# A change to a kernel

A Trainium2 kernel in Tile for eight cores. Each change is traced through the code before it is run; then its result is given, and at the end why.

## The inputs

From the reference program:

~~~python
D_MODEL = 1024
BATCH = 1
SEQ = 2048
DEPTH = 2
N_MIXERS = 2
N_GDN_LAYERS = (DEPTH + N_MIXERS - 1) // N_MIXERS
N_GLA_LAYERS = DEPTH // N_MIXERS
CHUNK = 64
CONV_K = 4
GDN_HEADS = 8
GDN_DK = 128
GDN_DV = 256
GDN_KEY = GDN_HEADS * GDN_DK
GDN_VAL = GDN_HEADS * GDN_DV
GDN_QKV = 2 * GDN_KEY + GDN_VAL
GDN_IN = GDN_QKV + GDN_VAL + 2 * GDN_HEADS
GLA_HEADS = 4
GLA_DK = 128
GLA_DV = 256
GLA_KEY = GLA_HEADS * GLA_DK
GLA_VAL = GLA_HEADS * GLA_DV
GLA_RANK = 16
GLA_GATE_NORM = 16.0
GLA_IN = 2 * GLA_KEY + 2 * GLA_VAL + GLA_RANK
DEEP_ALPHA = (2.0 * DEPTH) ** 0.25
DEEP_BETA = (8.0 * DEPTH) ** -0.25
LN_EPS = 1e-5
RMS_EPS = 1e-6
L2_EPS = 1e-6
kernel_name = "hybrid_gdn_gla_deepnorm"
_drawn_inputs = setup_float32
def setup_float32(seed: int = 0) -> dict:
    key = jax.random.key(0)
    ks = jax.random.split(key, 16)
    f32 = jnp.float32
    def nrm(k, shape, s):
        return jax.random.normal(k, shape, f32) * s
    NA, NB, D = N_GDN_LAYERS, N_GLA_LAYERS, D_MODEL
    x = nrm(ks[0], (BATCH, SEQ, D), 1.0)
    gdn_col = jnp.concatenate([jnp.ones((2 * GDN_KEY,), f32), jnp.full((GDN_VAL,), DEEP_BETA, f32),
                               jnp.ones((GDN_VAL + 2 * GDN_HEADS,), f32)])
    gdn_w_in = nrm(ks[1], (NA, D, GDN_IN), D ** -0.5) * gdn_col
    gdn_conv_w = nrm(ks[2], (NA, CONV_K, GDN_QKV), CONV_K ** -0.5)
    gdn_a_log = jnp.log(jax.random.uniform(ks[3], (NA, GDN_HEADS), f32, 1.0, 16.0))
    dt = jnp.exp(jax.random.uniform(ks[4], (NA, GDN_HEADS), f32, math.log(1e-3), math.log(1e-1)))
    gdn_dt_bias = dt + jnp.log(-jnp.expm1(-dt))
    gdn_norm_w = 1.0 + nrm(ks[5], (NA, GDN_DV), 0.02)
    gdn_w_out = nrm(ks[6], (NA, GDN_VAL, D), (GDN_VAL ** -0.5) * DEEP_BETA)
    gla_col = jnp.concatenate([jnp.ones((2 * GLA_KEY,), f32), jnp.full((GLA_VAL,), DEEP_BETA, f32),
                               jnp.ones((GLA_VAL + GLA_RANK,), f32)])
    gla_w_in = nrm(ks[7], (NB, D, GLA_IN), D ** -0.5) * gla_col
    gla_w_gk_up = nrm(ks[8], (NB, GLA_RANK, GLA_KEY), GLA_RANK ** -0.5)
    gla_b_gk = nrm(ks[9], (NB, GLA_KEY), 0.1)
    gla_norm_w = 1.0 + nrm(ks[10], (NB, GLA_DV), 0.02)
    gla_w_out = nrm(ks[11], (NB, GLA_VAL, D), (GLA_VAL ** -0.5) * DEEP_BETA)
    ln_g = 1.0 + nrm(ks[12], (DEPTH, D), 0.02)
    ln_b = nrm(ks[13], (DEPTH, D), 0.02)
    return {"x": x, "gdn_w_in": gdn_w_in, "gdn_conv_w": gdn_conv_w, "gdn_a_log": gdn_a_log,
            "gdn_dt_bias": gdn_dt_bias, "gdn_norm_w": gdn_norm_w, "gdn_w_out": gdn_w_out,
            "gla_w_in": gla_w_in, "gla_w_gk_up": gla_w_gk_up, "gla_b_gk": gla_b_gk,
            "gla_norm_w": gla_norm_w, "gla_w_out": gla_w_out, "ln_g": ln_g, "ln_b": ln_b}
def setup_float32(seed=0):
    import zlib
    import numpy as np
    out = dict(_drawn_inputs(seed))
    spreads = {}
    factors = {'gdn_norm_w': 8.0, 'gla_b_gk': 6.168, 'gla_norm_w': 8.0}
    for name, (base, spread) in spreads.items():
        noise = np.random.default_rng([zlib.crc32(name.encode()), seed]).standard_normal(out[name].shape)
        drawn = base * np.exp(spread * noise) if base else spread * noise
        out[name] = __import__('jax').numpy.asarray(drawn.astype(out[name].dtype))
    for name, factor in factors.items():
        out[name] = (out[name] * factor).astype(out[name].dtype)
    return out
def setup_inputs():
    return {k: jnp.asarray(v).astype(jnp.bfloat16) for k, v in setup_float32(0).items()}
~~~

## The kernel

This version passes the check below. Parts that the changes do not touch are left out, as marked.

~~~python
import numpy as np
import ml_dtypes
import concourse.bass as bass
import concourse.tile as tile
from concourse import mybir
from concourse.kernels.custom_comms.mesh import (
    tile_mesh_allgather_device,
    tile_mesh_alltoall_device,
)
from concourse.libnrt import PhysicalAddress, get_dma_mask_from_physical, logical_to_physical_core_id
BF = mybir.dt.bfloat16
F32 = mybir.dt.float32
F16 = mybir.dt.float16
U8 = mybir.dt.uint8
U16 = mybir.dt.uint16
AF = mybir.ActivationFunctionType
OP = mybir.AluOpType
ALPHA = 4.0 ** 0.25
GROUPS = [list(range(8))]
def input_shard_spec():
    return {}
def _consts():
# ... lines 23 to 48 left out
def kernel(tc, ins, outs):
    nc = tc.nc
    pid = nc.partition_id()
    ident, upper, lowst, masks, rm = _consts()
    bf = ml_dtypes.bfloat16
    consts = {
        "ident": nc.inline_tensor(ident.astype(bf), name="c_ident"),
        "cum": nc.inline_tensor(
            np.stack([upper, lowst, np.ones((128, 128), np.float32)], 1).astype(np.float16), name="c_cum"),
        "mask": nc.inline_tensor(masks, name="c_mask"),
        "rm": nc.inline_tensor(rm.astype(np.float16), name="c_rm"),
    }
    with (
        tc.sbuf_pool(name="wpool", bufs=1) as wp,
        tc.sbuf_pool(name="big", bufs=1) as big,
        tc.psum_pool(name="psA", bufs=3) as psA,
        tc.psum_pool(name="psR", bufs=2) as psR,
        tc.psum_pool(name="psS", bufs=1) as psS,
    ):
        run(tc, nc, ins, outs[0], pid, consts, wp, big, psA, psR, psS)
def gather_to_rank0(tc, dst, src):
    def route(logical, node):
        first = logical - logical % 8
        home = logical_to_physical_core_id(first, node, trn_type="TRN2")
        mine = logical_to_physical_core_id(logical, node, trn_type="TRN2")
        return PhysicalAddress.from_phys(home), get_dma_mask_from_physical(mine, home)
    with tc.collective(replica_groups=GROUPS, shared_outs=[dst[:]], sems=2) as cc:
        recv, passed = cc.sems
        inc = cc.remote_sem_update_broadcast(passed).ins.remote_sem_inc()
        for arm in tc.SwitchCoreId([mybir.EngineType.Pool], n=256):
            first = arm.logical - arm.logical % 8
            pa, mask = route(arm.logical, arm.node_id_4)
            total = sum(bin(route(first + i, arm.node_id_4)[1]).count("1") for i in range(8))
            cc.remote_dma(dst[:, arm.logical % 8, :], src[:], remote_sem=recv, pid=pa.pnc, routing_id=pa.rid,
                          dma_engine_mask=mask)
            if arm.logical == first:
                cc.wait_inc(recv, total, acquire=[dst[:]])
        cc.wait_inc(passed, inc, acquire=[dst[:]])
def bcast(ap, n):
    return ap.unsqueeze(1).to_broadcast([ap.shape[0], n, ap.shape[1]])
def merge(*lists):
    for l in lists:
        for u in l:
            u()
def run(tc, nc, ins, out, pid, consts, wp, big, psA, psR, psS):
    x = ins["x"]
    idb = wp.tile([128, 128], BF, name="idb")
    cum = wp.tile([128, 3, 128], F16, name="cum")
    msk = wp.tile([128, 15, 128], U16, name="msk")
    cols = wp.tile([128, 18], F32, name="cols")
    xTh = [big.tile([128, 8, 1024], BF, name=f"xT{t}", offset=16384 * t) for t in range(2)]
    w0 = big.tile([128, 8, 768], BF, name="w0", offset=32768)
    og = [None, None]
    l1 = Layer1(tc, nc, ins, out, pid, consts, wp, big, psA, psR, psS, idb, msk)
    def xs(k, a, b):
        return xTh[a // 1024][:, k, a % 1024:(b - 1) % 1024 + 1]
    win = ins["gdn_w_in"]
    conv = ins["gdn_conv_w"]
    with (
        tc.sbuf_pool(name="l0", bufs=1) as p0,
        tc.sbuf_pool(name="l0b", bufs=2) as p2,
        tc.sbuf_pool(name="l0c", bufs=3) as p3,
        tc.sbuf_pool(name="l0d", bufs=4) as p4,
        tc.sbuf_pool(name="l0e", bufs=8) as p8,
    ):
        wab = p0.tile([128, 8, 16], BF, name="wab")
        rows = p0.tile([18, 128], BF, name="rows")
        ab = p0.tile([128, 2, 8], BF, name="ab")
        EM = p0.tile([128, 16, 128], BF, name="EM")
        EB = p0.tile([128, 16, 128], BF, name="EB")
        dg = p0.tile([128, 16, 128], BF, name="dg")
        def xload(b):
            nc.sync.dma_start_transpose(out=xTh[b // 4][:, :, (b % 4) * 256:(b % 4 + 1) * 256], in_=x[0, b * 256:(b + 1) * 256, :])
        def wl(q, dst, src, n):
            q.dma_start(out=w0[:, :, dst:dst + n],
                        in_=win[0, :, bass.ds(src + pid * n, n)].rearrange("(k p) f -> p k f", p=128))
# ... lines 125 to 145 left out
        ones = p0.tile([128, 1], BF, name="ones")
        nc.vector.memset(ones[:], 1.0)
        S32 = p0.tile([128, 256], F32, name="S32")
        nc.vector.memset(S32[:], 0.0)
        half = p0.tile([128, 8], F32, name="half")
        nhalf = p0.tile([128, 8], F32, name="nhalf")
        nc.vector.memset(half[:], 0.5)
        nc.vector.memset(nhalf[:], -0.5)
        warm = p0.tile([128, 1], F32, name="warm")
        nc.gpsimd.tensor_tensor(out=warm[:], in0=half[:, 0:1], in1=half[:, 0:1], op=OP.pow)
        Ybuf = [p0.tile([128, 2, 128], BF, name=f"Y{j}") for j in range(3)]
# ... lines 157 to 159 left out
        def taps():
            ps = psA.tile([128, 18], F32, name="A")
            nc.tensor.matmul(ps[:], lhsT=rows[:], rhs=idb[0:18, 0:18], start=True, stop=True)
            nc.vector.tensor_copy(out=cols[:], in_=ps[:])
            for i in range(16):
                nc.vector.tensor_scalar(out=dg[:, i, :], in0=idb[:], scalar1=cols[:, i:i + 1], scalar2=None, op0=OP.mult)
        pv_ = nc.vector.partition_id()
        abf = p0.tile([128, 2, 8], F32, name="abf")
        ab1 = p0.tile([128, 2, 1], F32, name="ab1")
        ea = p0.tile([128, 1], F32, name="ea")
# ... lines 170 to 172 left out
        beta = p0.tile([128, 16], F32, name="beta")
        neg = p0.tile([128, 16], F32, name="neg")
        eg = p0.tile([128, 3, 16], F32, name="eg")
        gg = p0.tile([128, 16], F32, name="gg")
        g16 = p0.tile([128, 16], F16, name="g16")
        def gates(c0, c1):
            m = c1 - c0
            sl = slice(c0, c1)
            return [lambda: gates_a(c0, m, sl), lambda: gates_b(m, sl)] + [
                lambda b=b: gates_c(b) for b in range(c0, c1, 4)]
        def gates_a(c0, m, sl):
            lg = psA.tile([128, m, 16], F32, name="A")
# ... lines 185 to 188 left out
            lga = p0.tile([128, 12, 16], F32, name="lga")
            nc.vector.tensor_copy(out=lga[:, 0:m, :], in_=lg[:])
            bl = p2.tile([128, 12], F32, name="bl")
            zl = p2.tile([128, 12], F32, name="zl")
            az = p2.tile([128, 12], F32, name="az")
# ... lines 194 to 206 left out
        def gates_b(m, sl):
            gps = psA.tile([128, 3, m], F32, name="A")
            for j in range(3):
                nc.tensor.matmul(gps[:, j, :], lhsT=cum[:, j, :], rhs=g16[:, sl], start=True, stop=True)
            nc.scalar.activation(out=eg[:, :, sl], in_=gps[:], func=AF.Exp)
            nc.vector.tensor_scalar(out=neg[:, sl], in0=eg[:, 0, sl], scalar1=-1.0, scalar2=None, op0=OP.mult)
        def gates_c(b):
            gm = p2.tile([128, 4, 128], F16, name="gm")
# ... lines 215 to 217 left out
            pe = psA.tile([128, 4, 128], F32, name="A")
# ... lines 219 to 224 left out
            pb = psA.tile([128, 4, 128], F32, name="A")
# ... lines 226 to 230 left out
        def stage_p(b):
# ... lines 232 to 234 left out
            def start():
                d["pT"] = p2.tile([128, 4, 259], BF, name="pT")
                if b == 0:
                    nc.gpsimd.memset(d["pT"][:, :, 0:3], 0.0)
                else:
                    nc.gpsimd.tensor_copy(out=d["pT"][:, :, 0:3], in_=st[b - 1]["pT"][:, :, 256:259])
            def proj(f):
                def go():
                    if f == 2:
                        start()
                    pp = psA.tile([128, 2, 256], F32, name="A")
                    for i in range(2):
                        for k in range(8):
                            nc.tensor.matmul(pp[:, i, :], lhsT=w0[:, k, (f + i) * 128:(f + i + 1) * 128],
                                             rhs=xs(k, t0, t0 + 256), start=(k == 0), stop=(k == 7))
                    nc.scalar.activation(out=d["pT"][:, f:f + 2, 3:259], in_=pp[:], func=AF.Copy)
                return go
            def conv_kq():
                kq = d["kq"] = p2.tile([128, 2, 2, 128], BF, name="kq")
                pc = psA.tile([128, 2, 2, 128], F32, name="A")
                for f in range(2):
                    for j in range(4):
                        nc.tensor.matmul(pc[:, f, :, :], lhsT=dg[:, 4 * f + j, :], rhs=d["pT"][:, f, j:j + 256],
                                         start=(j == 0), stop=(j == 3))
                for f in range(2):
                    nc.scalar.activation(out=kq[:, :, 1 - f, :], in_=pc[:, f, :, :], func=AF.Silu)
            def conv_v():
                pc = psA.tile([128, 2, 256], F32, name="A")
                for i in range(2):
                    for h in range(2):
                        for j in range(4):
                            nc.tensor.matmul(pc[:, i, h * 128:(h + 1) * 128],
                                             lhsT=d["pT"][:, 2 + h, i * 128 + j:i * 128 + j + 128],
                                             rhs=dg[:, 8 + 4 * h + j, :], start=(j == 0), stop=(j == 3))
                d["vt"] = p2.tile([128, 2, 256], BF, name="vt")
                nc.scalar.activation(out=d["vt"][:], in_=pc[:], func=AF.Silu)
            def norms():
                kq = d["kq"]
                sq = p0.tile([128, 2, 2, 128], BF, name="sq")
                nc.vector.tensor_tensor(out=sq[:], in0=kq[:], in1=kq[:], op=OP.mult)
                pn = psA.tile([128, 2, 2], F32, name="A")
# ... lines 276 to 278 left out
                ss = d["ss"] = p8.tile([128, 2, 2], F32, name="ss")
                nc.vector.tensor_scalar(out=ss[:], in0=pn[:], scalar1=1e-6, scalar2=None, op0=OP.add)
                irk = p2.tile([128, 2], F32, name="irk")
                nc.gpsimd.tensor_tensor(out=irk[:], in0=ss[:, 0, :], in1=half[:, 0:2], op=OP.pow)
                cc = d["cc"] = p3.tile([128, 2], F32, name="cc")
                nc.vector.reciprocal(out=cc[:], in_=ss[:, 0, :])
                nc.vector.tensor_tensor(out=cc[:], in0=cc[:], in1=beta[:, n0:n0 + 2], op=OP.mult)
                ncc = d["ncc"] = p3.tile([128, 2], F32, name="ncc")
                nc.vector.tensor_scalar(out=ncc[:], in0=cc[:], scalar1=-1.0, scalar2=None, op0=OP.mult)
                vp = d["vp"] = p3.tile([128, 2, 256], BF, name="vp")
                for i in range(2):
                    nc.gpsimd.tensor_scalar(out=vp[:, i, :], in0=d["vt"][:, i, :], scalar1=irk[:, i:i + 1], scalar2=None, op0=OP.mult)
            def scores():
                kq = d["kq"]
                pq = psA.tile([128, 2, 2, 128], F32, name="A")
                for i in range(2):
                    nc.tensor.matmul(pq[:, i, :, :], lhsT=kq[:, i, 0, :], rhs=kq[:, i, :, :], start=True, stop=True)
                NT = d["NT"] = p2.tile([128, 2, 128], BF, name="NT")
                for i in range(2):
                    nc.vector.scalar_tensor_tensor(out=NT[:, i, :], in0=pq[:, i, 0, :], scalar=d["ncc"][:, i:i + 1],
                                                   in1=EM[:, n0 + i, :], op0=OP.mult, op1=OP.mult)
                qk = d["qk"] = p3.tile([128, 2, 128], BF, name="qk")
                nc.vector.tensor_tensor(out=qk[:], in0=pq[:, :, 1, :], in1=EM[:, n0:n0 + 2, :], op=OP.mult)
            def ktok():
                kq = d["kq"]
                pk = psA.tile([128, 2, 128], F32, name="A")
                for i in range(2):
                    nc.tensor.matmul(pk[:, i, :], lhsT=kq[:, i, 0, :], rhs=idb[:], start=True, stop=True)
                kw = d["kw"] = p3.tile([128, 2, 128], BF, name="kw")
                kd = d["kd"] = p3.tile([128, 2, 128], BF, name="kd")
# ... lines 309 to 312 left out
                qd = d["qd"] = p3.tile([128, 2, 128], BF, name="qd")
                nc.gpsimd.tensor_tensor(out=qd[:], in0=kq[:, :, 1, :], in1=EB[:, n0:n0 + 2, :], op=OP.mult)
            return [proj(2), proj(0), conv_v, conv_kq, norms, scores, ktok]
        def stage_r(b):
            d = st[b]
            units = []
            def first():
                X = d["X"] = p2.tile([128, 2, 128], BF, name="X")
                XT = d["XT"] = p3.tile([128, 2, 128], BF, name="XT")
                nc.gpsimd.tensor_copy(out=X[:], in_=bcast(idb[:], 2))
                nc.gpsimd.tensor_copy(out=XT[:], in_=bcast(idb[:], 2))
                pr = psR.tile([128, 2, 128], F32, name="R")
                for i in range(2):
                    nc.tensor.matmul(pr[:, i, :], lhsT=d["NT"][:, i, :], rhs=idb[:], start=True, stop=True)
                nc.vector.copy_predicated(XT[:], bcast(msk[:, 7, :], 2), d["NT"][:])
                nc.vector.copy_predicated(X[:], bcast(msk[:, 0, :], 2), pr[:])
            def half_of(ap, s, side):
                return ap.rearrange("p c f -> p (c f)").rearrange("p (n two s) -> p n two s", two=2, s=s)[:, :, side, :]
            def level(l):
                s = 1 << l
                nb = 64 >> l
                def ystep():
                    X, NT = d["X"], d["NT"]
                    py = psR.tile([128, 2, nb, s], F32, name="R")
                    for i in range(2):
                        nc.tensor.matmul(py[:, i, :, :], lhsT=NT[:, i, :], rhs=half_of(X[:, i:i + 1, :], s, 0),
                                         start=True, stop=True)
                    Y = d["Y"] = Ybuf[yi[0] % 3]
                    yi[0] += 1
                    nc.scalar.activation(out=half_of(Y[:], s, 0), in_=py[:].rearrange("p c n s -> p (c n) s"), func=AF.Copy)
                def xstep():
                    X, XT, Y = d["X"], d["XT"], d["Y"]
                    pt = psR.tile([128, 2, 2, nb, s], F32, name="R")
                    if l < 6:
                        for i in range(2):
                            nc.tensor.matmul(pt[:, 0, i, :, :], lhsT=XT[:, i, :], rhs=half_of(Y[:, i:i + 1, :], s, 0),
                                             start=True, stop=True)
                    for i in range(2):
                        nc.tensor.matmul(pt[:, 1, i, :, :], lhsT=Y[:, i, :], rhs=half_of(XT[:, i:i + 1, :], s, 1),
                                         start=True, stop=True)
                    mk = lambda j, side: half_of(msk[:, j:j + 1, :], s, side)
                    for i in range(2):
                        if l < 6:
                            nc.vector.copy_predicated(half_of(X[:, i:i + 1, :], s, 0), mk(l, 0), pt[:, 0, i, :, :])
                        nc.vector.copy_predicated(half_of(XT[:, i:i + 1, :], s, 1), mk(7 + l, 1), pt[:, 1, i, :, :])
                return [ystep, xstep]
# ... lines 359 to 361 left out
            def wstep():
                pw = psR.tile([128, 2, 128], F32, name="R")
                for i in range(2):
                    nc.tensor.matmul(pw[:, i, :], lhsT=d["kw"][:, i, :], rhs=d["XT"][:, i, :], start=True, stop=True)
                wT = d["wT"] = p2.tile([128, 2, 128], BF, name="wT")
                nc.scalar.activation(out=wT[:], in_=pw[:], func=AF.Copy)
# ... lines 368 to 370 left out
        def stage_s(b):
            d = st[b]
            def start():
                d["osb"] = p4.tile([128, 2, 256], BF, name="osb")
                d["so"] = p8.tile([128, 2], F32, name="so")
            def chunk_a(i):
                def go():
                    if i == 0:
                        start()
                    n = 2 * b + i
                    pv = psS.tile([128, 256], F32, name="pv")
                    nc.tensor.matmul(pv[:], lhsT=d["XT"][:, i, :], rhs=d["vp"][:, i, :], start=True, stop=(n == 0))
                    if n > 0:
                        nc.tensor.matmul(pv[:], lhsT=d["wT"][:, i, :], rhs=Sb[0][:], start=False, stop=True)
                    z = d["z"] = p2.tile([128, 256], BF, name="z")
                    nc.vector.tensor_scalar(out=z[:], in0=pv[:], scalar1=d["cc"][:, i:i + 1], scalar2=None, op0=OP.mult)
                    po = d["po"] = psS.tile([128, 256], F32, name="po")
                    if n > 0:
                        nc.tensor.matmul(po[:], lhsT=d["qd"][:, i, :], rhs=Sb[0][:], start=True, stop=False)
                return go
            def chunk_b(i):
                def go():
                    n = 2 * b + i
                    z, po = d["z"], d["po"]
                    if n < 15:
                        pS = psS.tile([128, 256], F32, name="pS")
                        nc.tensor.matmul(pS[:], lhsT=d["kd"][:, i, :], rhs=z[:], start=True, stop=True)
                        Sn = p2.tile([128, 256], BF, name="Sn")
                        nc.vector.scalar_tensor_tensor(out=Sn[:], in0=S32[:], scalar=eg[:, 2, n:n + 1], in1=pS[:],
                                                       op0=OP.mult, op1=OP.add)
                        nc.vector.scalar_tensor_tensor(out=S32[:], in0=S32[:], scalar=eg[:, 2, n:n + 1], in1=pS[:],
                                                       op0=OP.mult, op1=OP.add)
                        Sb[0] = Sn
                    nc.tensor.matmul(po[:], lhsT=d["qk"][:, i, :], rhs=z[:], start=(n == 0), stop=True)
                    nc.scalar.activation(out=d["osb"][:, i, :], in_=po[:], func=AF.Copy)
                    junk = p0.tile([128, 256], BF, name="junk")
                    nc.scalar.activation(out=junk[:], in_=po[:], func=AF.Square, accum_out=d["so"][:, i:i + 1])
                return go
            def rstd():
                t1 = p2.tile([128, 2], F32, name="t1")
                t2 = d["t2"] = p8.tile([128, 2], F32, name="t2")
                nc.vector.tensor_scalar(out=t1[:], in0=d["ss"][:, 1, :], scalar1=128e-6, scalar2=None, op0=OP.mult)
                nc.vector.scalar_tensor_tensor(out=t1[:], in0=d["so"][:], scalar=1.0 / 256, in1=t1[:], op0=OP.mult, op1=OP.add)
                nc.gpsimd.tensor_tensor(out=t2[:], in0=t1[:], in1=nhalf[:, 0:2], op=OP.pow)
            return [chunk_a(0), chunk_b(0), chunk_a(1), chunk_b(1), rstd]
        def stage_f(b):
            d = st[b]
            t0 = b * 256
            def gate():
                pp = psA.tile([128, 2, 256], F32, name="A")
                for i in range(2):
                    for k in range(8):
                        nc.tensor.matmul(pp[:, i, :], lhsT=w0[:, k, (4 + i) * 128:(5 + i) * 128],
                                         rhs=xs(k, t0, t0 + 256), start=(k == 0), stop=(k == 7))
                sg = d["sg"] = p3.tile([128, 2, 256], BF, name="sg")
                nc.scalar.activation(out=sg[:], in_=pp[:], func=AF.Silu)
            def fin():
                if b % 4 == 0:
                    og[b // 4] = wp.tile([128, 8, 2, 128], BF, name="og")
                dr = p2.tile([128, 2, 128], BF, name="dr")
                po2 = psS.tile([128, 2, 2, 128], F32, name="po")
# ... lines 432 to 453 left out
        for i in range(1, 10):
# ... lines 455 to 471 left out
            if i == 5:
# ... lines 473 to 475 left out
                early = {6 + j: u[cut[j]:cut[j + 1]] for j in range(4)}
                rest = u[cut[4]:]
        u1 = l1.units(1, og[1])
        u1[0]()
        for f in rest:
            f()
        for f in u1[1:]:
            f()
EARLY = [0, 7, 14, 24, 34]
class Layer1:
    def __init__(self, tc, nc, ins, out, pid, consts, wp, big, psA, psR, psS, idb, msk):
        self.__dict__.update(locals())
        self.rot = 0
        w = lambda shape, dt, name: wp.tile(shape, dt, name=name)
        self.rmt = w([128, 9, 128], F16, "rmt")
        self.lnr = w([128, 4, 1024], BF, "lnr")
        self.nw1 = w([128, 256], BF, "nw1")
        self.gup = w([17, 512], BF, "gup")
        self.wgl = w([128, 8, 16], BF, "wgl")
        self.nhalf = w([128, 8], F32, "nhalf1")
        self.ones = w([128, 1], F16, "ones1")
        self.glT = w([17, 128], BF, "glT")
        self.AT = w([128, 4, 128], BF, "AT")
        self.carry = w([128, 128], F32, "carry")
        nc.vector.memset(self.nhalf[:], -0.5)
        nc.vector.memset(self.ones[:], 1.0)
        nc.vector.memset(self.glT[:], 1.0)
        nc.vector.memset(self.AT[:], 0.0)
        nc.vector.memset(self.carry[:], 0.0)
        g = ins["gla_w_in"]
        rows = lambda ap: ap.rearrange("(k p) f -> p k f", p=128)
        src = [
            rows(ins["gdn_w_out"][0, 0:1024, :]), rows(ins["gdn_w_out"][0, 1024:2048, :]),
            rows(g[0, :, 0:1024]), rows(g[0, :, 1024:2048]), rows(g[0, :, 2048:3072]),
            rows(ins["gla_w_out"][0, :, :]),
        ]
        self.src = src * 2
        self.blk = []
    def load(self):
        j = len(self.blk)
        if j < len(self.src):
            t = self.big.tile([128, 8, 1024], BF, name=f"wb{j}", offset=(45056, 61440, 77824, 0)[j % 4])
            self.nc.sync.dma_start(out=t[:], in_=self.src[j])
            self.blk.append(t)
    def load_consts(self):
        q, ins = self.nc.sync, self.ins
        for i in range(2):
            q.dma_start(out=self.lnr[:, 2 * i, :], in_=ins["ln_g"][i:i + 1, :].partition_broadcast(128))
            q.dma_start(out=self.lnr[:, 2 * i + 1, :], in_=ins["ln_b"][i:i + 1, :].partition_broadcast(128))
        q.dma_start(out=self.gup[0:16, :], in_=ins["gla_w_gk_up"][0, :, :])
        q.dma_start(out=self.gup[16:17, :], in_=ins["gla_b_gk"][0:1, :])
        q.dma_start(out=self.rmt[:], in_=self.consts["rm"][:, :, :])
        q.dma_start(out=self.nw1[:], in_=ins["gla_norm_w"][0:1, :].partition_broadcast(128))
        q.dma_start(out=self.wgl[:], in_=ins["gla_w_in"][0, :, 3072:3088].rearrange("(k p) f -> p k f", p=128))
    def load_first(self):
        for _ in range(3):
            self.load()
    def ps(self, shape, dt=F32):
        if self.wide:
            pool, name = [(self.psA, "A"), (self.psR, "R"), (self.psA, "A"), (self.psS, "pv"), (self.psA, "A"),
                          (self.psR, "R"), (self.psS, "po"), (self.psS, "pS")][self.rot % 8]
            self.rot += 1
            return pool.tile(shape, dt, name=name)
        return self.psA.tile(shape, dt, name="A")
    def norm_begin(self, r, c):
        if c == 0:
            self.st = self.wp.tile([128, 2, 6], F32, name="lnst")
        self.nc.vector.bn_stats(out=self.st[:, c, :], in_=r[:, c * 512:(c + 1) * 512])
    def norm_end(self, r, li, res):
        nc = self.nc
        mv = self.wp.tile([128, 2], F32, name="lnmv")
        rs = self.wp.tile([128, 2], F32, name="lnrs")
        nc.vector.bn_aggr(out=mv[:], in_=self.st[:])
        nc.vector.tensor_scalar(out=rs[:, 0:1], in0=mv[:, 1:2], scalar1=1e-5, scalar2=None, op0=OP.add)
        nc.gpsimd.tensor_tensor(out=rs[:, 1:2], in0=rs[:, 0:1], in1=self.nhalf[:, 0:1], op=OP.pow)
        for c in range(2):
            sl = slice(c * 512, (c + 1) * 512)
            nc.vector.scalar_tensor_tensor(out=r[:, sl], in0=r[:, sl], scalar=mv[:, 0:1], in1=self.lnr[:, 2 * li, sl],
                                           op0=OP.subtract, op1=OP.mult)
        for c in range(2):
            sl = slice(c * 512, (c + 1) * 512)
            nc.vector.scalar_tensor_tensor(out=res[:, sl], in0=r[:, sl], scalar=rs[:, 1:2],
                                           in1=self.lnr[:, 2 * li + 1, sl], op0=OP.mult, op1=OP.add)
    def units(self, t, og):
        tc, nc, ins, pid, wp, big, idb, msk = self.tc, self.nc, self.ins, self.pid, self.wp, self.big, self.idb, self.msk
        W = self.blk
        base = 6 * t
        d = {}
        mk = lambda shape, dt, name: wp.tile(shape, dt, name=name)
        ps = lambda shape, dt=F32: self.ps(shape, dt)
        def exchange():
            self.wide = t == 1
            d["ogr"] = mk([128, 8, 2, 128], BF, "ogr")
            tile_mesh_alltoall_device(tc, d["ogr"][:].rearrange("p r h c -> p r (h c)"),
                                      og[:].rearrange("p r h c -> p r (h c)"), replica_groups=GROUPS)
        def outproj(half, c):
            def go():
                if half == 0 and c == 0:
                    d["xres"] = mk([128, 1024], BF, "xres")
                    nc.sync.dma_start(out=d["xres"][:], in_=ins["x"][0, bass.ds(pid * 128 + t * 1024, 128), :])
                if half == 0:
                    d["py", c] = ps([128, 512])
                py = d["py", c]
                for k in range(half * 8, half * 8 + 8):
                    nc.tensor.matmul(py[:], lhsT=d["ogr"][:, k // 2, k % 2, :],
                                     rhs=W[base + half][:, k % 8, c * 512:(c + 1) * 512], start=(k == 0), stop=(k == 15))
                if half == 1:
                    if c == 0:
                        d["r"] = mk([128, 1024], F32, "r")
                    nc.vector.scalar_tensor_tensor(out=d["r"][:, c * 512:(c + 1) * 512],
                                                   in0=d["xres"][:, c * 512:(c + 1) * 512],
                                                   scalar=ALPHA, in1=py[:], op0=OP.mult, op1=OP.add)
                    self.norm_begin(d["r"], c)
                if c == 1:
                    self.load()
            return go
        def ln1():
            d["x1"] = mk([128, 1024], BF, "x1")
            self.norm_end(d["r"], 0, d["x1"])
        def tr1():
            d["x1T"] = mk([128, 8, 128], BF, "x1T")
            for c in range(2):
                pt = ps([128, 4, 128], BF)
                for k in range(4):
                    nc.tensor.transpose(pt[:, k, :], d["x1"][:, (4 * c + k) * 128:(4 * c + k + 1) * 128], idb[:])
                if c == 0:
                    nc.scalar.activation(out=d["x1T"][:, 0:4, :], in_=pt[:], func=AF.Copy)
                else:
                    nc.vector.tensor_copy(out=d["x1T"][:, 4:8, :], in_=pt[:])
        def low():
            pl = ps([16, 128])
            for k in range(8):
                nc.tensor.matmul(pl[:], lhsT=self.wgl[:, k, :], rhs=d["x1T"][:, k, :], start=(k == 0), stop=(k == 7))
            nc.vector.tensor_copy(out=self.glT[0:16, :], in_=pl[:])
        def gk():
            pz = ps([128, 512])
            nc.tensor.matmul(pz[:], lhsT=self.glT[:], rhs=self.gup[:], start=True, stop=True)
            zz = mk([128, 1024], F32, "r")
            z, az = zz[:, 0:512], zz[:, 512:1024]
            nc.scalar.activation(out=az, in_=pz[:], func=AF.Abs)
            nc.vector.tensor_copy(out=z, in_=pz[:])
            nc.scalar.activation(out=az, in_=az, func=AF.Exp, scale=-1.0)
            nc.scalar.activation(out=az, in_=az, func=AF.Ln, bias=1.0)
            nc.vector.scalar_tensor_tensor(out=az, in0=z, scalar=0.0, in1=az, op0=OP.min, op1=OP.subtract)
            d["g16"] = mk([128, 512], F16, "g161")
            nc.vector.tensor_scalar(out=d["g16"][:], in0=az, scalar1=-60000.0, scalar2=None, op0=OP.max)
        def feat(name, off):
            def go():
                pp = ps([128, 4, 128])
                for f in range(4):
                    c0 = off + f * 128
                    for k in range(8):
                        nc.tensor.matmul(pp[:, f, :], lhsT=W[base + 2][:, k, c0:c0 + 128], rhs=d["x1T"][:, k, :],
                                         start=(k == 0), stop=(k == 7))
                d[name] = mk([128, 4, 128], BF, name)
                nc.scalar.activation(out=d[name][:], in_=pp[:], func=AF.Copy)
                if name == "qT":
                    self.load()
            return go
        def tok(name, blk, c):
            def go():
                if c == 0:
                    d[name] = mk([128, 1024], BF, name)
                pp = ps([128, 512])
                for k in range(8):
                    nc.tensor.matmul(pp[:], lhsT=d["x1T"][:, k, :], rhs=W[base + blk][:, k, c * 512:(c + 1) * 512],
                                     start=(k == 0), stop=(k == 7))
                o = d[name][:, c * 512:(c + 1) * 512]
                if blk == 3:
                    nc.scalar.activation(out=o, in_=pp[:], func=AF.Copy)
                else:
                    nc.scalar.activation(out=o, in_=pp[:], func=AF.Silu)
                    o2 = o.rearrange("p (h e) -> p h e", e=256)
                    nc.vector.tensor_tensor(out=o2, in0=o2, in1=bcast(self.nw1[:], 2), op=OP.mult)
                if c == 1:
                    self.load()
            return go
        def decay(a, e, hs):
            def go():
                if "E1" not in d:
                    d["E1"] = mk([128, 9, 512], BF, "E1")
                for h in hs:
                    pe = ps([128, 4, 128])
                    nc.tensor.matmul(pe[:, 0:e - a, :], lhsT=d["g16"][:, h * 128:(h + 1) * 128], rhs=self.rmt[:, a:e, :],
                                     start=True, stop=True)
                    nc.scalar.activation(out=d["E1"][:, a:e, h * 128:(h + 1) * 128], in_=pe[:, 0:e - a, :], func=AF.Exp,
                                         scale=1.0 / 16)
            return go
        def lay(name):
            return d[name][:].rearrange("p h c -> p (h c)")
        def state_a():
# ... lines 667 to 675 left out
            for h in range(4):
                nc.tensor.transpose(pk[:, h, :], e[:, h * 128:(h + 1) * 128], idb[:])
            d["kd"] = mk([128, 4, 128], BF, "kd1")
            nc.vector.tensor_copy(out=d["kd"][:], in_=pk[:])
        def state_b():
            ssb = d["ssend"][:, :, 0:64].bitcast(BF)
            for hp in range(2):
                pS = ps([128, 2, 256])
                for i in range(2):
                    h = 2 * hp + i
                    nc.tensor.matmul(pS[:, i, :], lhsT=d["kd"][:, h, :], rhs=d["v1"][:, h * 256:(h + 1) * 256],
                                     start=True, stop=True)
                o = ssb[:, 4 * hp:4 * hp + 4, :]
                i_ = pS[:].rearrange("p a (b c) -> p (a b) c", c=128)
                if hp == 0:
                    nc.vector.tensor_copy(out=o, in_=i_)
                else:
                    nc.scalar.activation(out=o, in_=i_, func=AF.Copy)
        def send():
            d["srecv"] = mk([128, 8, 65], F32, "srecv")
            tile_mesh_alltoall_device(tc, d["srecv"][:], d["ssend"][:], replica_groups=GROUPS)
        def qf():
            e = d["E1"][:, 7, :]
            d["qf"] = e.rearrange("p (h c) -> p h c", h=4)
            nc.vector.tensor_tensor(out=e, in0=lay("qT"), in1=e, op=OP.mult)
        def scan():
            srb = d["srecv"][:, :, 0:64].bitcast(BF)
            pre = d["pre"] = mk([128, 1024], BF, "xres")
            P = self.carry
            for m in range(8):
                nc.scalar.activation(out=pre[:, m * 128:(m + 1) * 128], in_=P[:], func=AF.Copy)
                Pn = mk([128, 128], F32, f"carry{m % 2}")
                nc.vector.scalar_tensor_tensor(out=Pn[:], in0=P[:], scalar=d["srecv"][:, m, 64:65], in1=srb[:, m, :],
                                               op0=OP.mult, op1=OP.add)
                P = Pn
            self.carry = P
        def back():
            d["Sin"] = mk([128, 8, 128], BF, "Sin")
            tile_mesh_alltoall_device(tc, d["Sin"][:], d["pre"][:].rearrange("p (r c) -> p r c", r=8), replica_groups=GROUPS)
        def level(l):
            s = 64 >> l
            v = lambda ap, side: ap.rearrange("p (n two s) -> p n two s", two=2, s=s)[:, :, side, :]
            def go():
                for (side, src) in ((0, "kT"), (1, "qT")):
                    e = v(d["E1"][:, l, :], side)
                    nc.vector.tensor_tensor(out=e, in0=v(lay(src), side), in1=e, op=OP.mult)
                pg = ps([128, 4, 128 // (2 * s), s])
                for h in range(4):
                    e = d["E1"][:, l, h * 128:(h + 1) * 128]
                    nc.tensor.matmul(pg[:, h, :, :], lhsT=e, rhs=v(e, 1), start=True, stop=True)
                mm = msk[:, 13 - l, :].rearrange("p (n two s) -> p n two s", two=2, s=s)[:, :, 1, :]
                nc.vector.copy_predicated(
                    self.AT[:].rearrange("p h (n two s) -> p h n two s", two=2, s=s)[:, :, :, 1, :],
                    mm.unsqueeze(1).to_broadcast([128, 4, 128 // (2 * s), s]), pg[:])
            return go
        def diag():
            pg = ps([128, 4, 128])
            for h in range(4):
                nc.tensor.matmul(pg[:, h, :], lhsT=d["kT"][:, h, :], rhs=d["qT"][:, h, :], start=True, stop=True)
            nc.vector.copy_predicated(self.AT[:], bcast(msk[:, 14, :], 4), pg[:])
        def outs_(hp):
            def go():
                if hp == 0:
                    d["so"] = mk([128, 4], F32, "so1")
                    d["o"] = []
                o = ps([128, 2, 256])
                d["o"].append(o)
                for i in range(2):
                    h = 2 * hp + i
                    nc.tensor.matmul(o[:, i, :], lhsT=self.AT[:, h, :], rhs=d["v1"][:, h * 256:(h + 1) * 256], start=True, stop=False)
                    nc.tensor.matmul(o[:, i, :], lhsT=d["qf"][:, h, :], rhs=d["Sin"][:, 2 * h:2 * h + 2, :], start=False, stop=True)
                    junk = mk([128, 256], BF, "junk1")
                    nc.scalar.activation(out=junk[:], in_=o[:, i, :], func=AF.Square, accum_out=d["so"][:, h:h + 1])
            return go
        def rms():
            rs = mk([128, 4], F32, "rs1")
            nc.vector.tensor_scalar(out=rs[:], in0=d["so"][:], scalar1=1.0 / 256, scalar2=128e-6, op0=OP.mult, op1=OP.add)
            nc.gpsimd.tensor_tensor(out=rs[:], in0=rs[:], in1=self.nhalf[:, 0:4], op=OP.pow)
            d["ogt"] = mk([128, 1024], BF, "xres")
            for h in range(4):
                nc.vector.scalar_tensor_tensor(out=d["ogt"][:, h * 256:(h + 1) * 256], in0=d["o"][h // 2][:, h % 2, :],
                                               scalar=rs[:, h:h + 1], in1=d["sg1"][:, h * 256:(h + 1) * 256],
                                               op0=OP.mult, op1=OP.mult)
        def tr2():
            d["oT"] = mk([128, 8, 128], BF, "x1T")
            for c in range(2):
                pt = ps([128, 4, 128], BF)
                for k in range(4):
                    nc.tensor.transpose(pt[:, k, :], d["ogt"][:, (4 * c + k) * 128:(4 * c + k + 1) * 128], idb[:])
                if c == 0:
                    nc.scalar.activation(out=d["oT"][:, 0:4, :], in_=pt[:], func=AF.Copy)
                else:
                    nc.vector.tensor_copy(out=d["oT"][:, 4:8, :], in_=pt[:])
        def proj2(c):
            def go():
                py = ps([128, 512])
                for k in range(8):
                    nc.tensor.matmul(py[:], lhsT=d["oT"][:, k, :], rhs=W[base + 5][:, k, c * 512:(c + 1) * 512],
                                     start=(k == 0), stop=(k == 7))
                if c == 0:
                    d["r"] = mk([128, 1024], F32, "r")
                nc.vector.scalar_tensor_tensor(out=d["r"][:, c * 512:(c + 1) * 512], in0=d["x1"][:, c * 512:(c + 1) * 512],
                                               scalar=ALPHA, in1=py[:], op0=OP.mult, op1=OP.add)
                self.norm_begin(d["r"], c)
                if c == 1:
                    self.load()
            return go
        def ln2():
            d["y"] = mk([128, 1024], BF, "v1")
            self.norm_end(d["r"], 1, d["y"])
        def gather():
            if t == 0:
                yall = self.yall = big.tile([128, 8, 1024], BF, name="yall", offset=16384)
                tile_mesh_allgather_device(tc, yall[:], d["y"][:], "R P F -> S P R F", replica_groups=GROUPS)
            else:
                yall = self.yall
                gather_to_rank0(tc, yall, d["y"])
            nc.sync.dma_start(
                out=self.out[0, t * 1024:(t + 1) * 1024, :].rearrange("(r p) f -> p r f", p=128), in_=yall[:])
        return [
            exchange, outproj(0, 0), outproj(0, 1), outproj(1, 0), outproj(1, 1), ln1, tr1,
            low, feat("kT", 512), gk, feat("qT", 0), tok("v1", 3, 0), tok("v1", 3, 1), decay(6, 9, range(4)),
            state_a, decay(0, 3, range(2)), state_b, decay(0, 3, range(2, 4)), send, decay(3, 6, range(2)), qf, decay(3, 6, range(2, 4)), tok("sg1", 4, 0), tok("sg1", 4, 1),
            level(0), level(1), scan, level(2), back, level(3), level(4), level(5), level(6), diag,
            outs_(0), outs_(1), rms, tr2, proj2(0), proj2(1), ln2, gather,
        ]
~~~

## The check

Each version is built for the chip and then run in the instruction-level simulator with its race detector on. The run must end, and the outputs must be finite and agree with the reference within bounds. A version can fail by a data race, a semaphore race, a deadlock, NaN or inf, wrong values, a read of memory that it has not written, or a refusal by the build. The simulator fills memory that was never written with NaN and refuses most reads of bytes that still belong to an earlier tile. Tile gives a tile its slot at its first write; tiles of one tag take their slots in the order in which the code first writes them, while other ready work may be reordered; a deadlock over slots is found when the kernel is built. The race detector takes semaphore waits and drains, with what follows from them, as order. Queue order serves between TensorE's matmuls and transposes, except in the row-tile case below; on another engine it does not order a compute instruction's write after an earlier compute instruction's read, whatever the distance. It also counts as data races, when nothing orders them, two engines on one PSUM bank and 32-partition quadrant, reads included; two matmuls from different row tiles of one tiling mode into one bank and quadrant; and two Pool instructions in which different Q7 cores both read or both write the same 16 partitions, the cores being counted from each operand's start partition. A wait on an engine's compute instruction covers its earlier compute instructions. Most reads of SBUF or PSUM bytes last written under another tensor's name are refused, padding included.

## Change 1, to the kernel above

~~~diff
--- before.py
+++ after.py
@@ -72,18 +72,23 @@
         home = logical_to_physical_core_id(first, node, trn_type="TRN2")
         mine = logical_to_physical_core_id(logical, node, trn_type="TRN2")
         return PhysicalAddress.from_phys(home), get_dma_mask_from_physical(mine, home)
-    with tc.collective(replica_groups=GROUPS, shared_outs=[dst[:]], sems=2) as cc:
-        recv, passed = cc.sems
+    w = 1024 // PIECES
+    with tc.collective(replica_groups=GROUPS, shared_outs=[dst[:]], sems=PIECES + 1) as cc:
+        passed = cc.sems[PIECES]
         inc = cc.remote_sem_update_broadcast(passed).ins.remote_sem_inc()
         for arm in tc.SwitchCoreId([mybir.EngineType.Pool], n=256):
             first = arm.logical - arm.logical % 8
             pa, mask = route(arm.logical, arm.node_id_4)
             total = sum(bin(route(first + i, arm.node_id_4)[1]).count("1") for i in range(8))
-            cc.remote_dma(dst[:, arm.logical % 8, :], src[:], remote_sem=recv, pid=pa.pnc, routing_id=pa.rid,
-                          dma_engine_mask=mask)
+            for j in range(PIECES):
+                sl = slice(j * w, (j + 1) * w)
+                cc.remote_dma(dst[:, arm.logical % 8, sl], src[:, sl], remote_sem=cc.sems[j], pid=pa.pnc,
+                              routing_id=pa.rid, dma_engine_mask=mask)
             if arm.logical == first:
-                cc.wait_inc(recv, total, acquire=[dst[:]])
-        cc.wait_inc(passed, inc, acquire=[dst[:]])
+                for j in range(PIECES):
+                    cc.wait_inc(cc.sems[j], total, acquire=[dst[:, :, j * w:(j + 1) * w]])
+        cc.wait_inc(passed, inc, acquire=[dst[:, :, 0:w]])
+PIECES = 4
 def bcast(ap, n):
     return ap.unsqueeze(1).to_broadcast([ap.shape[0], n, ap.shape[1]])
 def merge(*lists):
@@ -476,12 +481,10 @@
                 early = {6 + j: u[cut[j]:cut[j + 1]] for j in range(4)}
                 rest = u[cut[4]:]
         u1 = l1.units(1, og[1])
-        u1[0]()
-        for f in rest:
-            f()
-        for f in u1[1:]:
+        for f in u1[:1] + rest[:-HOLD] + u1[1:6] + rest[-HOLD:] + u1[6:]:
             f()
 EARLY = [0, 7, 14, 24, 34]
+HOLD = 4
 class Layer1:
     def __init__(self, tc, nc, ins, out, pid, consts, wp, big, psA, psR, psS, idb, msk):
         self.__dict__.update(locals())
@@ -548,14 +551,17 @@
         nc.vector.bn_aggr(out=mv[:], in_=self.st[:])
         nc.vector.tensor_scalar(out=rs[:, 0:1], in0=mv[:, 1:2], scalar1=1e-5, scalar2=None, op0=OP.add)
         nc.gpsimd.tensor_tensor(out=rs[:, 1:2], in0=rs[:, 0:1], in1=self.nhalf[:, 0:1], op=OP.pow)
-        for c in range(2):
-            sl = slice(c * 512, (c + 1) * 512)
-            nc.vector.scalar_tensor_tensor(out=r[:, sl], in0=r[:, sl], scalar=mv[:, 0:1], in1=self.lnr[:, 2 * li, sl],
-                                           op0=OP.subtract, op1=OP.mult)
-        for c in range(2):
-            sl = slice(c * 512, (c + 1) * 512)
-            nc.vector.scalar_tensor_tensor(out=res[:, sl], in0=r[:, sl], scalar=rs[:, 1:2],
-                                           in1=self.lnr[:, 2 * li + 1, sl], op0=OP.mult, op1=OP.add)
+        lo, hi = slice(0, 512), slice(512, 1024)
+        g, bb = self.lnr[:, 2 * li, :], self.lnr[:, 2 * li + 1, :]
+        nc.vector.scalar_tensor_tensor(out=r[:, lo], in0=r[:, lo], scalar=mv[:, 0:1], in1=g[:, lo],
+                                       op0=OP.subtract, op1=OP.mult)
+        nc.vector.scalar_tensor_tensor(out=mv[:, 1:2], in0=mv[:, 0:1], scalar=-1.0, in1=rs[:, 1:2],
+                                       op0=OP.mult, op1=OP.mult)
+        nc.scalar.activation(out=res[:, hi], in_=r[:, hi], func=AF.Identity, scale=rs[:, 1:2], bias=mv[:, 1:2])
+        nc.vector.scalar_tensor_tensor(out=res[:, lo], in0=r[:, lo], scalar=rs[:, 1:2], in1=bb[:, lo],
+                                       op0=OP.mult, op1=OP.add)
+        nc.vector.tensor_tensor(out=res[:, hi], in0=res[:, hi], in1=g[:, hi], op=OP.mult)
+        nc.vector.tensor_tensor(out=res[:, hi], in0=res[:, hi], in1=bb[:, hi], op=OP.add)
     def units(self, t, og):
         tc, nc, ins, pid, wp, big, idb, msk = self.tc, self.nc, self.ins, self.pid, self.wp, self.big, self.idb, self.msk
         W = self.blk
@@ -701,14 +707,20 @@
         def scan():
             srb = d["srecv"][:, :, 0:64].bitcast(BF)
             pre = d["pre"] = mk([128, 1024], BF, "xres")
-            P = self.carry
+            run_ = mk([128, 1024], F32, "r")
+            P = self.carry[:]
+            nc.scalar.activation(out=pre[:, 0:128], in_=P, func=AF.Copy)
+            last = mk([128, 128], F32, f"carry{t}")
             for m in range(8):
-                nc.scalar.activation(out=pre[:, m * 128:(m + 1) * 128], in_=P[:], func=AF.Copy)
-                Pn = mk([128, 128], F32, f"carry{m % 2}")
-                nc.vector.scalar_tensor_tensor(out=Pn[:], in0=P[:], scalar=d["srecv"][:, m, 64:65], in1=srb[:, m, :],
+                nxt = run_[:, m * 128:(m + 1) * 128] if m < 7 else last[:]
+                nc.vector.scalar_tensor_tensor(out=nxt, in0=P, scalar=d["srecv"][:, m, 64:65], in1=srb[:, m, :],
                                                op0=OP.mult, op1=OP.add)
-                P = Pn
-            self.carry = P
+                P = nxt
+                if m in (2, 4, 6):
+                    lo = {2: 0, 4: 3, 6: 5}[m]
+                    nc.scalar.activation(out=pre[:, (lo + 1) * 128:(m + 2) * 128], in_=run_[:, lo * 128:(m + 1) * 128],
+                                         func=AF.Copy)
+            self.carry = last
         def back():
             d["Sin"] = mk([128, 8, 128], BF, "Sin")
             tile_mesh_alltoall_device(tc, d["Sin"][:], d["pre"][:].rearrange("p (r c) -> p r c", r=8), replica_groups=GROUPS)
@@ -718,7 +730,8 @@
             def go():
                 for (side, src) in ((0, "kT"), (1, "qT")):
                     e = v(d["E1"][:, l, :], side)
-                    nc.vector.tensor_tensor(out=e, in0=v(lay(src), side), in1=e, op=OP.mult)
+                    eng = nc.gpsimd if side == 1 and l >= 4 else nc.vector
+                    eng.tensor_tensor(out=e, in0=v(lay(src), side), in1=e, op=OP.mult)
                 pg = ps([128, 4, 128 // (2 * s), s])
                 for h in range(4):
                     e = d["E1"][:, l, h * 128:(h + 1) * 128]
@@ -747,25 +760,30 @@
                     junk = mk([128, 256], BF, "junk1")
                     nc.scalar.activation(out=junk[:], in_=o[:, i, :], func=AF.Square, accum_out=d["so"][:, h:h + 1])
             return go
-        def rms():
-            rs = mk([128, 4], F32, "rs1")
-            nc.vector.tensor_scalar(out=rs[:], in0=d["so"][:], scalar1=1.0 / 256, scalar2=128e-6, op0=OP.mult, op1=OP.add)
-            nc.gpsimd.tensor_tensor(out=rs[:], in0=rs[:], in1=self.nhalf[:, 0:4], op=OP.pow)
-            d["ogt"] = mk([128, 1024], BF, "xres")
-            for h in range(4):
-                nc.vector.scalar_tensor_tensor(out=d["ogt"][:, h * 256:(h + 1) * 256], in0=d["o"][h // 2][:, h % 2, :],
-                                               scalar=rs[:, h:h + 1], in1=d["sg1"][:, h * 256:(h + 1) * 256],
-                                               op0=OP.mult, op1=OP.mult)
-        def tr2():
-            d["oT"] = mk([128, 8, 128], BF, "x1T")
-            for c in range(2):
+        def rms(hp):
+            def go():
+                sl = slice(2 * hp, 2 * hp + 2)
+                rs = mk([128, 2], F32, f"rs{hp}")
+                nc.vector.tensor_scalar(out=rs[:], in0=d["so"][:, sl], scalar1=1.0 / 256, scalar2=128e-6,
+                                        op0=OP.mult, op1=OP.add)
+                nc.gpsimd.tensor_tensor(out=rs[:], in0=rs[:], in1=self.nhalf[:, 0:2], op=OP.pow)
+                for i in range(2):
+                    o = d["sg1"][:, (2 * hp + i) * 256:(2 * hp + i + 1) * 256]
+                    nc.vector.scalar_tensor_tensor(out=o, in0=d["o"][hp][:, i, :], scalar=rs[:, i:i + 1], in1=o,
+                                                   op0=OP.mult, op1=OP.mult)
+            return go
+        def tr2(c):
+            def go():
+                if c == 0:
+                    d["oT"] = mk([128, 8, 128], BF, "x1T")
                 pt = ps([128, 4, 128], BF)
                 for k in range(4):
-                    nc.tensor.transpose(pt[:, k, :], d["ogt"][:, (4 * c + k) * 128:(4 * c + k + 1) * 128], idb[:])
+                    nc.tensor.transpose(pt[:, k, :], d["sg1"][:, (4 * c + k) * 128:(4 * c + k + 1) * 128], idb[:])
                 if c == 0:
                     nc.scalar.activation(out=d["oT"][:, 0:4, :], in_=pt[:], func=AF.Copy)
                 else:
                     nc.vector.tensor_copy(out=d["oT"][:, 4:8, :], in_=pt[:])
+            return go
         def proj2(c):
             def go():
                 py = ps([128, 512])
@@ -790,12 +808,15 @@
             else:
                 yall = self.yall
                 gather_to_rank0(tc, yall, d["y"])
-            nc.sync.dma_start(
-                out=self.out[0, t * 1024:(t + 1) * 1024, :].rearrange("(r p) f -> p r f", p=128), in_=yall[:])
+            n = 1 if t == 0 else PIECES
+            for j in range(n):
+                sl = slice(j * (1024 // n), (j + 1) * (1024 // n))
+                nc.sync.dma_start(
+                    out=self.out[0, t * 1024:(t + 1) * 1024, sl].rearrange("(r p) f -> p r f", p=128), in_=yall[:, :, sl])
         return [
             exchange, outproj(0, 0), outproj(0, 1), outproj(1, 0), outproj(1, 1), ln1, tr1,
             low, feat("kT", 512), gk, feat("qT", 0), tok("v1", 3, 0), tok("v1", 3, 1), decay(6, 9, range(4)),
             state_a, decay(0, 3, range(2)), state_b, decay(0, 3, range(2, 4)), send, decay(3, 6, range(2)), qf, decay(3, 6, range(2, 4)), tok("sg1", 4, 0), tok("sg1", 4, 1),
             level(0), level(1), scan, level(2), back, level(3), level(4), level(5), level(6), diag,
-            outs_(0), outs_(1), rms, tr2, proj2(0), proj2(1), ln2, gather,
+            outs_(0), outs_(1), rms(0), rms(1), tr2(0), tr2(1), proj2(0), proj2(1), ln2, gather,
         ]
~~~

### Trace

1. The diff, hunk by hunk.
 - `gather_to_rank0`: one remote DMA per core becomes `PIECES = 4` of 256 columns, on five semaphores; `passed` moves to index 4 and its acquire shrinks to `dst[:, :, 0:w]`.
 - Tail of `run`: the order becomes `u1[:1] + rest[:-HOLD] + u1[1:6] + rest[-HOLD:] + u1[6:]`, `HOLD = 4`. This moves tags `xres`, `r`, `x1`, `lnst`, `lnmv`, `lnrs` and blocks `wb9`, `wb10`, `wb11`.
 - `norm_end`: the upper half goes through ScalarE `Identity` with scale `rs[:, 1:2]` and bias `mv[:, 1:2]`.
 - `scan`: prefix states go into a tile of tag `r`; the final state takes `carry{t}`.
 - `level`: for l = 4, 5, 6 the side-1 multiply moves to GpSimd.
 - `rms` and `tr2`: split by half, result in place in `sg1`; tag `rs1` is replaced by `rs0`, `rs1` at two columns; `ogt` disappears.
 - `gather`: four output DMAs for t = 1. The unit list grows by two.

2. Semaphores of the gather. Each core sends one DMA per piece to core `first`, and `remote_sem=cc.sems[j]`. The old count `total` summed the mask bits of eight routes for one DMA per core; each `sems[j]` still receives exactly one DMA per core with the same masks, so `total` per piece is right. Could one piece's increment meet another's wait? No: j = 0..3 have separate semaphores and `passed` is `cc.sems[4]`. Columns 0:256, 256:512, 512:768 and 768:1024 cover the 1024.

3. Output DMAs of t = 1. On rank 0, piece j is acquired by `cc.wait_inc(cc.sems[j], total, acquire=[dst[:, :, j * w:(j + 1) * w]])`, the same slice that `yall[:, :, sl]` reads. On other cores `yall` holds the bytes of the t = 0 all-gather, so those reads are of written memory. How the builder carries an acquire inside an arm to a reader outside it is not printed, and nothing here rests on it.

4. `norm_end` arithmetic. `mv[:, 1:2]` (variance) is read into `rs[:, 0:1]` and then overwritten with mean × −1 × rstd. ScalarE gives rstd·r − mean·rstd, then × g, then + b: the same as (r − mean)·g·rstd + b. The operands are [128, 1] fp32 pointers, which the Trainium skill's ScalarE page allows for scale and bias. One fact to keep: this function reads `r` and writes `res` in the same instructions, for both halves.

5. `scan` trips. Before the loop `pre[:, 0:128]` takes the carry. m = 0 writes `run_[0:128]`, m = 1 `run_[128:256]`, m = 2 `run_[256:384]`, then the copy `run_[0:384]` to `pre[128:512]`. At m = 4, `run_[384:640]` goes to `pre[512:768]`; at m = 6, `run_[640:896]` to `pre[768:1024]`. m = 7 writes `last`. All eight prefix blocks are filled, and the unwritten `run_[896:1024]` is never read. `carry0` and `carry1` are separate tags, so the t = 1 scan reads `carry0` while writing `carry1`.

6. `level`, `rms`, `tr2`. The GpSimd multiply has only SBUF operands (`E1`, `qT`) starting at partition 0, so PSUM is not touched and core ownership matches. `rms(hp)` reads and writes heads 2hp and 2hp+1 of `sg1`, with `o` in PSUM as the only PSUM tensor input. `tr2(c)` transposes columns 512c to 512c+511, which `rms(c)` finished. These close.

7. The new order in real units. The unit list has 7 + 7 + 10 + 10 = 34 entries before `outs_(0)`, then ten: `outs_(0)`, `outs_(1)`, `rms(0)`, `rms(1)`, `tr2(0)`, `tr2(1)`, `proj2(0)`, `proj2(1)`, `ln2`, `gather`. The assignments of `u` and `cut` are left out, but `rest` is a tail of `u`. With `u` the t = 0 list, its last four are `proj2(0)`, `proj2(1)`, `ln2`, `gather`. `u1[1:6]` is `outproj(0,0)`, `outproj(0,1)`, `outproj(1,0)`, `outproj(1,1)`, `ln1` of t = 1. So `ln1` of t = 1 is now written before `proj2` of t = 0.

8. Weight blocks under that order. Loads so far for t = 0: three from `load_first`, then 3, 4, 5, 6, 7, 8. `tok("sg1", 4, 1)` issues load 8, over `wb4`, whose last reader it is. `outproj(0,1)` of t = 1 now issues load 9 at offset 61440, over `wb5`, still to be read by `W[base + 5]` in `proj2` of t = 0. Is that an overwrite? Under slot release the first write of `wb9` waits for all accessors of `wb5`. No reader of `wb9` comes before `tok("v1", 3, ...)` of t = 1, so by itself it can only be late.

9. Tag `x1`. `ln1` does `d["x1"] = mk([128, 1024], BF, "x1")`, and `mk` allocates in `wp`, the pool `wpool` with `bufs=1`. The `d` is separate per call of `units`, but the slot is one. Is the t = 0 tile still live when t = 1 writes? `proj2(c)` reads `in0=d["x1"][:, c * 512:(c + 1) * 512]`, the t = 0 tile, and both `proj2` units now come after `ln1` of t = 1. Hence the first write of x1(t=1), which is in `norm_end`, must wait for the t = 0 `proj2` residual adds. That alone might be solved by reordering ready work, so the adds' own needs have to be followed.

10. Tag `r`. `outproj(1, 0)` of t = 1 takes `d["r"] = mk([128, 1024], F32, "r")` and writes it; the earlier holder, `run_` of the t = 0 scan, is finished, so the slot is granted. `proj2(0)` of t = 0 then takes a new `mk([128, 1024], F32, "r")`, also with one slot. Tiles of one tag are first written in code order, so r(t=0, proj2) comes after r(t=1) and needs its release. That release needs every accessor of r(t=1), including the `norm_end` instructions `nc.scalar.activation(out=res[:, hi], in_=r[:, hi], ...)` and `scalar_tensor_tensor(out=res[:, lo], in0=r[:, lo], ...)`, whose `res` is x1(t=1).

11. Closing the loop. x1(t=1) waits for x1(t=0) to be released, so for the `proj2` adds of t = 0. Those adds write r(t=0, proj2), which waits for r(t=1), so for the reads in `norm_end` of t = 1. Those reads write x1(t=1). No instruction on this cycle can start first, and reordering does not help because each edge is a slot held by the next. In the old order all of `rest` preceded `outproj` of t = 1, so x1(t=0) was already free and the cycle did not exist. Swapping the t = 1 `r` ahead is barred by the code order within the tag.

12. Other shared state of the moved units: `self.st` is created by `norm_begin(r, 0)` and consumed by `norm_end` before the next half's statistics, so `lnst`, `lnmv` and `lnrs` pass in sequence. Tag `xres` is clear, because `ogt` no longer uses it and `pre` of t = 0 has been sent.

13. Weighing. The gather, norm, scan and rms edits trace clean. The `HOLD` reorder makes a closed wait between the single slots of `x1` and `r`, certain on every schedule and met while slots are being assigned, before any simulated value. The assumption is that the unseen `u` is the t = 0 unit list, which the printed `EARLY` and `rest = u[cut[4]:]` fit. The forecast is a slot deadlock found by the build.

Verdict before the run: it deadlocks (chance of passing: 4 in 100).

### Result

The version deadlocked.

~~~text
concourse.bass_interp.DeadlockException: Deadlock detected!
Tile r_3081 (needed by I-3082, InstTensorScalarPtr from kernel.py::795) is waiting for a slot of tag 'r' (without tag= or offset=, a tile's tag is its name) of pool 'wpool' (bufs=1); all of that tag's slots are held by r_3044.
Tile x1_3060 (needed by I-3069, InstTensorScalarPtr from kernel.py::561) is waiting for a slot of tag 'x1' (without tag= or offset=, a tile's tag is its name) of pool 'wpool' (bufs=1); all of that tag's slots are held by x1_2155.
If the tiles on a line above must be live at the same time, raise bufs= for their tag or give some of them another tag.
Core 0, ins I-3070, InstTensorTensor from kernel.py::563 deadlocked waiting for instruction I-3068, InstActivation from kernel.py::560 to complete in instruction I-3070
Core 0, ins I-3071, InstTensorTensor from kernel.py::564 deadlocked waiting for instruction I-3070, InstTensorTensor from kernel.py::563 to complete in instruction I-3071
Core 0, ins I-3084, InstBNStats from kernel.py::546 deadlocked waiting for instruction I-3082, InstTensorScalarPtr from kernel.py::795 to complete in instruction I-3084
Core 0, ins I-3095, InstBNStats from kernel.py::546 deadlocked waiting for instruction I-3094, InstTensorScalarPtr from kernel.py::795 to complete in instruction I-3095
Core 0, ins I-3101, InstBNStatsAggregate from kernel.py::551 deadlocked waiting for instruction I-3084, InstBNStats from kernel.py::546 to complete in instruction I-3101
Core 0, ins I-3101, InstBNStatsAggregate from kernel.py::551 deadlocked waiting for instruction I-3095, InstBNStats from kernel.py::546 to complete in instruction I-3101
Core 0, ins I-3102, InstTensorScalarPtr from kernel.py::552 deadlocked waiting for instruction I-3101, InstBNStatsAggregate from kernel.py::551 to complete in instruction I-3102
[cut]
~~~

## Trying a fix

Steps 9 to 11 found it: `r_3081` (line 795, `proj2`) waits on `r_3044`, and `x1_3060` (line 561, `norm_end`) on `x1_2155`. Stopping at `u1[1:5]` would still strand `r`, so the early slice must end before `outproj(1, 0)`. The message is cut.

~~~diff
--- before.py
+++ after.py
@@ -482,5 +482,5 @@
                 rest = u[cut[4]:]
         u1 = l1.units(1, og[1])
-        for f in u1[:1] + rest[:-HOLD] + u1[1:6] + rest[-HOLD:] + u1[6:]:
+        for f in u1[:1] + rest[:-HOLD] + u1[1:3] + rest[-HOLD:] + u1[3:]:
             f()
 EARLY = [0, 7, 14, 24, 34]
~~~

Only `outproj(0, 0)` and `outproj(0, 1)` of t = 1 now precede the held units; they take `xres` and two PSUM tiles, neither `r` nor `x1`. With the two `proj2` tiles that makes four consecutive entries of the rotation, at most two of them tag `A` with three slots. `outproj(0, 1)` of t = 1 still issues the load of `wb9` ahead of the last reader of `wb5`, and under slot release its first write waits for that reader. SBUF does not grow. The main remaining risk is a fault in the gather or norm edits that the deadlock hid. Chance of passing: 85 in 100.

The patched version passed the check.

The run confirms that the cycle is gone. The patch cures it but gives up the early placing of `outproj(1, 0)`, `outproj(1, 1)` and `ln1` of t = 1; it was not run on a chip. "Only `outproj(0, 0)` and `outproj(0, 1)`" is inexact, for `exchange` precedes too. "must end before `outproj(1, 0)`" holds only with both tags at one slot: a separate `x1` tag for t = 1 would break the cycle too (not run).

## Why change 1 failed

A slot passes to the next tile of its tag only when every accessor of its holder has finished, and the first writes of one tag stay in code order. The single slots come from `wpool` with `bufs=1`, which `mk` uses for both halves. Before the change all of `rest` preceded `u1[1:]`, so the t = 0 `proj2` had finished with both tags before t = 1 took either.

On a chip. The build stops while the instructions are being ordered, so no program exists and nothing reaches a chip.

The trace in hindsight. One sentence of step 11 is the wrong way round: the t = 1 `r` is already ahead in the code. The swap that would open the cycle, and that code order within the tag bars, is putting the `r` of the t = 0 `proj2` ahead of it. The verdict does not turn on that slip; steps 9, 10 and 11 decided it. Step 3 says that nothing rests on how an acquire inside an arm reaches a reader outside it, but its own closing does: the output DMAs come after the switch. Tile makes a dependent after the join wait for the largest count that the arms announce, so on rank 0 each output DMA waits for its piece and the closing holds. Step 7 recounts to 34 entries before `outs_(0)` and ten after; that the last units of `rest` are those of t = 0 rested on the left-out assignment of `u`, which the message bears out for `proj2`. Step 8's load of `wb9` ahead of the last reader of `wb5` stands in the patched version too: `outproj(0, 1)` of t = 1 issues it ahead of `proj2` of t = 0, and that version passed. The patched version keeps the split gather and the `norm_end`, `scan`, `level`, `rms` and `tr2` edits, so those closings stand as far as the check goes.

To carry over. When units of one half are moved ahead of units of the other, list every tag both halves use with its number of slots, and draw who must release each slot. Two tags crossed in opposite order, as `x1` and `r` here, close a cycle that reordering cannot open when all slots of both are held and each holder's release waits for a slot of the other tag.
